# A change to a kernel

A Trainium2 kernel in raw Bass. Each change is traced through the code before it is run; then its result is given, and at the end why.

## The inputs

From the reference program:

~~~python
D_MODEL = 1024
BATCH = 1
SEQ = 2048
DEPTH = 2
MIX_WIDTH = D_MODEL
BRANCH = MIX_WIDTH // 2
GLA_HEADS = 4
GLA_DK = BRANCH // 2 // GLA_HEADS
GLA_DV = BRANCH // GLA_HEADS
GLA_RANK = 16
GLA_TAU = 16.0
GLA_CHUNK = 64
SGU_GROUPS = 4
SGU_CHUNK = 128
SGU_CH = BRANCH // SGU_GROUPS
RET_HEADS = 4
RET_DK = BRANCH // 2 // RET_HEADS
RET_DV = BRANCH // RET_HEADS
RET_CHUNK = 128
ROPE_BASE = 10000.0
POOL_WINDOWS = (2, 4, 8, 16)
POOL_CH = BRANCH // len(POOL_WINDOWS)
DN_ALPHA = (2 * DEPTH) ** 0.25
DN_BETA = (8 * DEPTH) ** -0.25
LN_EPS = 1e-5
EVEN_SIZES = (GLA_HEADS * GLA_DK, GLA_HEADS * GLA_DK, BRANCH, BRANCH, GLA_RANK,
              BRANCH, BRANCH, BRANCH)
ODD_SIZES = (RET_HEADS * RET_DK, RET_HEADS * RET_DK, BRANCH, BRANCH,
             BRANCH, BRANCH)
DEPTH_2 = 1
H_A = 4
DK_A = 128
DV_A = 128
W_A = H_A * DV_A
CONV_W = 4
CHUNK = 64
H_B = 4
R_KV = 128
DV_B = 128
W_B = H_B * DV_B
H_IDX = 8
D_IDX = 64
TOPK_MAX = 256
Q_BLOCK = 128
N_BUCKETS = 32
def setup_inputs(seed=0):
    out = dict(first_inputs(seed))
    for name, value in second_inputs(seed + 1).items():
        if name != "x":
            out[name + "_2"] = value
    return out
def setup_inputs(seed=0):
    import zlib
    import numpy as np
    out = dict(_drawn_inputs(seed))
    spreads = {}
    factors = {'l0_w_a2': 3.321,
     'l0_b_a': 7.945,
     'l0_gla_norm_g': 3.48,
     'l0_sgu_ln_g': 8.0,
     'l0_sgu_ln_b': 8.0,
     'l0_b_s': 5.332,
     'l1_ret_norm_g': 3.554,
     'l1_pool_scale': 7.653,
     'b_ada_2': 4.463,
     'g_gdn_2': 14.971,
     'g_kv_2': 8.0,
     'rel_bias_2': 5.045,
     'g_post_2': 3.889}
    for name, (base, spread) in spreads.items():
        noise = np.random.default_rng([zlib.crc32(name.encode()), seed]).standard_normal(out[name].shape)
        drawn = base * np.exp(spread * noise) if base else spread * noise
        out[name] = __import__('jax').numpy.asarray(drawn.astype(out[name].dtype))
    for name, factor in factors.items():
        out[name] = (out[name] * factor).astype(out[name].dtype)
    return out
~~~

## The kernel

This version passes the check below. Parts that the changes do not touch are left out, as marked.

~~~python
import math
from contextlib import ExitStack
import numpy as np
import concourse.bass as bass
from concourse import mybir
F32 = mybir.dt.float32
BF16 = mybir.dt.bfloat16
I32 = mybir.dt.int32
ALU = mybir.AluOpType
ACT = mybir.ActivationFunctionType
AX = mybir.AxisListType
P = 128
SEQ, D = 2048, 1024
BLOCKS = SEQ // P
KT = D // P
# ... lines 16 to 23 left out
    def __init__(self, sem, per=1):
        self.sem, self.per, self.first = sem, per, 0
# ... lines 26 to 28 left out
    def inc(self):
        return self.sem, 1
    def upto(self, i, k=None):
        return self.sem, i * self.per + (self.per if k is None else k) + self.first
# ... lines 33 to 48 left out
        self.eng, self.sem, self.count = eng, sem, 0
    def inc(self):
        self.count += 1
        return self.sem, 1
    def settle(self):
        self.eng.wait_ge(self.sem, self.count)
# ... lines 55 to 59 left out
    def __init__(self, r, p, last=False):
        self.r, self.p, self.i, self.last = r, p, 2 * r + p, last
        self.q = 1 - p
class Ahead:
    def __init__(self, sem, name, W_in, weights, parts, rows=None, xb=None):
        wv = weights.rearrange("(k p) n -> p k n", p=P)
        self.W_in, self.parts, self.rows, self.xb = W_in, [[(W_in[:, :, to:to + n], wv[:, :, a:a + n]) for to, a, n in part]
                                                           for part in parts], rows, xb
        self.w_loaded = [Signal(sem(f"{name}_w_in{n}")) for n in range(len(parts))]
        self.x_in = [Signal(sem(f"{name}_x_in{n}")) for n in range(2)]
# ... lines 70 to 78 left out
    def load_rows(self, eng, n):
        eng.dma_start(self.xb[:, n, :], self.rows[n * P:(n + 1) * P, :]).then_inc(self.x_in[n].sem, 16)
# ... lines 81 to 89 left out
class Turned:
    def __init__(self, sem, hT, stored):
        self.hT, self.stored, self.h_in = hT, stored, Signal(sem("s_h_in"))
    def load(self, eng, i):
        eng.dma_start(self.hT[:], self.stored[i]).then_inc(self.h_in.sem, 16)
class Modulation:
    def __init__(self, sem, arena, parts, pre):
        at = KT * DELTA_W
        self.parts, self.rows, self.pre, self.pre_d = parts, arena[:, at:at + 3 * D], arena[:, at + 3 * D:at + 4 * D], pre
        assert at + 4 * D <= ODD_TABLES
        self.loaded, self.gates_loaded, self.made = (Signal(sem("mod_" + n)) for n in ("loaded", "gates_loaded", "made"))
        self.banks = []
    def load(self, eng, a, b, loaded):
        eng.dma_start(self.rows[:, a:b], self.parts[:, a:b]).then_inc(loaded.sem, 16)
    def sums(self, pe, ones):
        pe.wait_ge(self.loaded.sem, 32)
        for bank, n in zip(self.banks, (2, 3, 0, 1)):
            pe.matmul(bank[:], ones, self.rows[:, n * 512:(n + 1) * 512], start=True, stop=True).then_inc(*self.made.inc())
    def load_pre(self, eng):
        eng.dma_start(self.pre, self.pre_d).then_inc(self.loaded.sem, 16)
class Carve:
    def __init__(self, ap, at):
        self.ap, self.at = ap, at
    def __call__(self, *shape):
        n = math.prod(shape)
        t, self.at = self.ap[:, self.at:self.at + n], self.at + n
        assert self.at <= self.ap.shape[1]
# ... lines 117 to 119 left out
class Streamed:
    def __init__(self, sem, name, take, width, weights, places, rows, xb, units):
        self.n = n = width // 8
        w = [take(KT, 2 * n) for _ in range(2)]
# ... lines 124 to 130 left out
        self.rows, self.xb, self.units, self.rest = rows, xb, units, take
        self.wv, self.places = weights.rearrange("(k p) n -> p k n", p=P), places
        self.w_in = [[Signal(sem(f"{name}_w_in{g}{h}")) for h in range(2)] for g in range(4)]
        self.x_in = [Signal(sem(f"{name}_x_in{p}")) for p in range(2)]
# ... lines 135 to 145 left out
    def load_rows(self, eng, r):
        for p in range(2):
            eng.dma_start(self.xb[:, p, :], self.rows[bass.ds(r * (2 * P) + p * P, P), :]).then_inc(self.x_in[p].sem, 16)
    def turn(self, pe, banks, r, ident, free=None):
        for j in range(4):
            p, half = j // 2, j % 2
            if half == 0:
                pe.wait_ge(self.x_in[p].sem, 16 * r + 16)
            if free is not None and j >= 2:
                pe.wait_ge(*free[j - 2])
            for k in range(4):
                t = 4 * half + k
                m = pe.transpose(banks[j][:, k * P:(k + 1) * P], self.xb[:, p, t * P:(t + 1) * P], ident[:])
            m.then_inc(*self.turned.inc())
    def product(self, pe, bank, r, g, k):
# ... lines 161 to 187 left out
        rows = (self.a11, self.s2, self.a12, self.s3, self.s1, self.a22, self.s4)[k]
        cols = (self.w11[t], self.t2, self.w21[t], self.t3, self.t1[t], self.t4[t], self.w22[t])[k]
        for kk in range(4):
            m = pe.matmul(bank[(g + k) % 2][:, 0:self.n], rows[:, kk * P:(kk + 1) * P], cols[:, kk, :],
# ... lines 192 to 262 left out
        self.i, self.last = 2 * self.r + p, last_pair and p == 1
# ... lines 264 to 289 left out
def even_layer(nc, x, ident_d, w_a2, b_a, gla_g, sgu_g, sgu_b, w_s, b_s, w_out, ln_g, ln_b, consts, x_next,
               own, xb, ident, ahead, angles):
    chunk_d, causal_d, tril_d = consts
    O_QK, O_V, O_ALR, O_USV, O_GA, O_GB = 0, 512, 1024, 1040, 2064, 2576
    with ExitStack() as ctx:
        sem = ctx.enter_context(Semaphores(nc, "e_"))
        def sb(name, shape, dt=F32):
            return ctx.enter_context(nc.sbuf_tensor("e_" + name, shape, dt))
        def sig(name, per=1):
            return Signal(sem(name), per)
        beside = own.rest
        W_out = sb("w_out", [P, KT, D])
# ... lines 302 to 327 left out
        S = sb("S", [P, 2, P])
# ... lines 329 to 331 left out
        catT, cat = gt, gl
# ... lines 333 to 339 left out
        lnst = sb("lnst", [P, 2, 6])
        lnmv = sb("lnmv", [P, 2])
        lnrs = sb("lnrs", [P, 1])
        bank = [ctx.enter_context(nc.psum_tensor(f"e_ps{n}", [P, 512], F32)) for n in range(8)]
        zk, bTp, qkTp, scp, Up, op = bank[2], bank[3], bank[4], bank[5], bank[6], bank[7]
# ... lines 345 to 351 stand in the diff
        alr_made, alr_ready = sig("alr_made"), sig("alr_ready")
        z_made, lse_ready, la_ready = sig("z_made"), sig("lse"), sig("la_ready")
        decay_made, decay_ready = sig("decay_made"), sig("decay_ready", 3)
        qkT_made, qkd_ready, kst_ready = sig("qkT_made"), sig("qkd_ready"), sig("kst_ready")
# ... lines 356 to 364 left out
        y_made, r_ready, lnmv_ready, lnrs_ready, lnn_ready, out_ready = (
            sig("y_made"), sig("r_ready"), sig("lnmv"), sig("lnrs"), sig("lnn"), sig("out_ready"))
        orders = {n: sem("order_" + n) for n in ("act", "dve", "pool")}
        started = [s.start() for s in (r_ready, kst_ready, y_made, stored)]
# ... lines 369 to 376 left out
        def _(sp):
# ... lines 378 to 383 left out
            with nc.allow_non_contiguous_dma(reason="small tables"):
# ... lines 385 to 394 left out
            def residual(i):
                sp.wait_ge(*catT_made.upto(i))
                sp.dma_start(cat[:], x[bass.ds(i * P, P), :]).then_inc(resid_in.sem, 16)
            def store(i):
                sp.wait_ge(*out_ready.upto(i))
                sp.dma_start(x_next[bass.ds(i * P, P), :], cat[:]).then_inc(stored.sem, 16)
# ... lines 401 to 425 left out
            sp.wait_ge(stored.sem, 16 * (BLOCKS - 4) + 1)
# ... lines 427 to 429 left out
            sp.wait_ge(stored.sem, 16 * BLOCKS + 1)
        @block.tensor
        def _(pe):
# ... lines 433 to 441 left out
            pe.wait_ge(*setup.upto(0))
            pe.wait_ge(*ws_ready.upto(0))
            def body(b):
# ... lines 445 to 504 left out
                for half, ready in enumerate((oa_ready, cb_ready)):
                    pe.wait_ge(*ready.upto(i))
                    for k in range(4):
                        t = 4 * half + k
                        m = pe.transpose((qkTp, scp)[half][:, k * P:(k + 1) * P], cat[:, t * P:(t + 1) * P], ident[:])
                    m.then_inc(*catT_made.inc())
                    if not b.last:
                        fill(1)
                pe.wait_ge(wout_loaded.sem, 16)
                for half in range(2):
                    for k in range(KT):
                        if half == 0 and k % 4 == 0:
# ... lines 517 to 522 stand in the diff
        @block.scalar
        def _(act):
            o = Order(act, orders["act"])
            act.preload_act_table_set(TABLES)
            def sigmoid(dst, src, scale, ready):
# ... lines 528 to 533 left out
            act.wait_ge(*setup.upto(0))
# ... lines 535 to 537 left out
            def body(b):
                i, r, u = b.i, b.r, b.unit
                (one, *at1), (two, *at2), _ = b.groups(own, ahead)
                act.wait_ge(*y_made.before(i))
# ... lines 542 to 556 left out
                act.wait_ge(stored.sem, 16 * i + 1)
                act.activation(gl[:], usv[u], ACT.Square, scale=GELU_A).then_inc(*usq_ready.inc())
# ... lines 559 to 570 left out
                act.activation(sq[:], op[:], ACT.Square).then_inc(*sq_ready.inc())
# ... lines 572 to 587 left out
        def _(dve):
# ... lines 589 to 594 left out
            dve.memset(st6[:], 0.0).then_inc(*setup.inc())
# ... lines 596 to 611 left out
            def body(b):
# ... lines 613 to 655 left out
                for g in range(4):
                    dve.bn_stats(st6[:, g, :], usv[u][:, 512 + g * P:512 + (g + 1) * P]).then_inc(*o.inc())
# ... lines 658 to 675 left out
                dve.wait_ge(stored.sem, 16 * i + 1)
                dve.wait_ge(*rs_ready.upto(i))
                dve.wait_ge(*gate_ready.upto(i))
                for h in range(4):
                    dve.scalar_tensor_tensor(cat[:, h * P:(h + 1) * P], op[:, h * P:(h + 1) * P], rs[:, h:h + 1],
# ... lines 681 to 683 left out
                for g in range(4):
                    dve.scalar_tensor_tensor(cat[:, 512 + g * P:512 + (g + 1) * P], Up[:, g * P:(g + 1) * P], bsT[:, g:g + 1],
                                             usv[u][:, g * P:(g + 1) * P], ALU.add, ALU.mult)\
                       .then_inc(*(ob_ready if g == 3 else o).inc())
                if not b.last:
# ... lines 689 to 702 stand in the diff
                if b.last:
                    two.combine(dve, bank, *at2, 1)
                dve.wait_ge(*lnrs_ready.upto(i))
                dve.tensor_scalar(cat[:], cat[:], lnmv[:, 0:1], lnrs[:, 0:1], ALU.subtract, ALU.mult)\
                   .then_inc(*lnn_ready.inc())
                if b.last:
                    two.combine(dve, bank, *at2, 2)
                    dve.wait_ge(*lnn_ready.upto(i))
                    dve.tensor_tensor(cat[:], cat[:], ln_grow, ALU.mult).then_inc(*o.inc())
                    o.settle()
                    dve.tensor_tensor(cat[:], cat[:], ln_brow, ALU.add).then_inc(*out_ready.inc())
# ... lines 714 to 719 left out
        def _(pool):
            o = Order(pool, orders["pool"])
            pool.wait_ge(loaded.sem, NSMALL)
            def body(b):
# ... lines 724 to 741 left out
                pool.tensor_tensor(cat[:, 512:1024], cat[:, 512:1024], gb[u], ALU.mult).then_inc(*cb_ready.inc())
                if not b.last:
                    pool.wait_ge(*lnn_ready.upto(i))
                    pool.tensor_tensor(cat[:], cat[:], ln_grow, ALU.mult).then_inc(*o.inc())
                    o.settle()
                    pool.tensor_tensor(cat[:], cat[:], ln_brow, ALU.add).then_inc(*out_ready.inc())
# ... lines 748 to 756 left out
def odd_layer(nc, x, angles, c, w_ada, b_ada, ret_g, w_pool, pool_scale, w_out, ln_g, ln_b, consts, x_next, own, arena, xb,
# ... lines 758 to 760 left out
    with ExitStack() as ctx:
        sem = ctx.enter_context(Semaphores(nc, "o_"))
        def sb(name, shape, dt=F32):
            return ctx.enter_context(nc.sbuf_tensor("o_" + name, shape, dt))
        def sig(name, per=1):
            return Signal(sem(name), per)
        beside = Carve(arena, ODD_TABLES)
        W_out = sb("w_out", [P, KT, D])
# ... lines 769 to 785 left out
        scratch = sb("scratch", [P, (KT + 1) * ADA_N])
        ang, red, turns = (scratch[:, 512 * n:512 * n + 512].rearrange("p (b j) -> p b j", b=BLOCKS) for n in range(3))
        ada = scratch[:].rearrange("p (k n) -> p k n", k=KT + 1)
        ada_sum = sb("ada_sum", [P, ADA_N])
        ccol = sb("ccol", [P, KT + 1])
        csig = sb("csig", [P, KT])
# ... lines 792 to 803 left out
        S = sb("S", [P, 2, P])
        pT = sb("pT", [P, 4, P])
        gt = sb("gt", [P, 1024])
        cat = sb("cat", [P, 1024])
        catT, gates_last, cat_last = gt, mod.rows[:, 2 * D:3 * D], trig
# ... lines 809 to 811 left out
        lnst = sb("lnst", [P, 2, 6])
        lnmv = sb("lnmv", [P, 2])
        lnrs = sb("lnrs", [P, 1])
        bank = [ctx.enter_context(nc.psum_tensor(f"o_ps{n}", [P, 512], F32)) for n in range(4)] + mod.banks
        y0, y1, qkTp, scp, Up, op = bank[2], bank[3], bank[4], bank[5], bank[6], bank[7]
        turned = op, scp, bank[0], bank[1]
# ... lines 818 to 824 stand in the diff
        sc_made, probs_ready, U_made, o_made, S_ready = sig("sc_made"), sig("probs"), sig("U_made"), sig("o_made"), sig("S_ready")
        gsig_ready, gate_ready, ones_ready = sig("gsig"), sig("gate"), sig("ones")
        mv_ready, rs_ready, oc_ready = sig("mv"), sig("rs"), sig("oc")
        pT_made, pT_ready, pd_made, od_ready = sig("pT_made"), sig("pT_ready"), sig("pd_made"), sig("od")
        catT_made, catT_ready = sig("catT_made", 2), sig("catT_ready", 2)
        y_made, r_ready, lnmv_ready, lnrs_ready, lnn_ready, out_ready = (
            sig("y_made"), sig("r_ready"), sig("lnmv"), sig("lnrs"), sig("lnn"), sig("out_ready"))
        orders = {n: sem("order_" + n) for n in ("act", "dve", "pool")}
        started = [s.start() for s in (S_ready, catT_ready, r_ready, y_made, qkT_made, rot_ready, stored, ada_made, ada_stored)]
# ... lines 834 to 841 left out
        def _(sp):
            for s in started:
                sp.sem_inc(s, 1)
            with nc.allow_non_contiguous_dma(reason="small tables"):
                for dst, src in small:
                    sp.dma_start(dst, src).then_inc(loaded.sem, 16)
                sp.dma_start(ccol[:, 0:KT], c.rearrange("(k p) -> p k", p=P)).then_inc(c_loaded.sem, 16)
            sp.dma_start(W_out[:], w_out.rearrange("(k p) n -> p k n", p=P)).then_inc(wout_loaded.sem, 16)
            sp.wait_ge(*setup.upto(0))
            def load_ada(i):
                sp.wait_ge(*ada_made.before(i))
                sp.dma_start(ada[:, 0:KT, :], ada_v[:, :, bass.ds(i * ADA_N, ADA_N)]).then_inc(ada_in.sem, 16)
                sp.dma_start(ada[0:1, KT, :], b_ada[bass.ds(i * ADA_N, ADA_N)].unsqueeze(0)).then_inc(ada_in.sem, 16)
# ... lines 855 to 857 left out
            def body(b, rows=True):
# ... lines 859 to 864 left out
                if b.p == 0 and rows:
                    sp.wait_ge(*own.turned.upto(r + 1))
                    own.load_rows(sp, r + 2)
                if not b.last:
                    load_residual(i, cat)
# ... lines 870 to 872 left out
                if b.p == 1 and rows:
# ... lines 874 to 891 left out
                sp.dma_start(x_next[bass.ds(i * P, P), :], (cat_last if b.last else cat)[:]).then_inc(stored.sem, 16)
# ... lines 893 to 896 left out
            for p in range(2):
                body(PairBlk(BLOCKS // 4 - 1, 0, p), rows=False)
            sp.wait_ge(stored.sem, 16 * (BLOCKS - 2) + 1)
            for n in range(2):
                ahead.load_rows(sp, n)
            for p in range(2):
                body(PairBlk(BLOCKS // 4 - 1, 1, p, last_pair=True), rows=False)
            sp.wait_ge(stored.sem, 16 * BLOCKS + 1)
        @block.tensor
        def _(pe):
# ... lines 907 to 930 left out
            def body(b):
# ... lines 932 to 983 left out
                for half, ready in ((1, od_ready), (0, oc_ready)):
                    pe.wait_ge(*ready.upto(i))
                    for k in range(4):
                        t = 4 * half + k
                        m = pe.transpose((qkTp, scp)[half][:, k * P:(k + 1) * P], (cat_last if b.last else cat)[:, t * P:(t + 1) * P],
# ... lines 989 to 992 left out
                    pe.wait_ge(wout_loaded.sem, 16)
                for half in range(2):
                    for n, k in enumerate((4, 5, 6, 7, 0, 1, 2, 3)):
                        if half == 0 and n % 4 == 0:
# ... lines 997 to 1002 stand in the diff
                    mod.sums(pe, kst[:, 0:P])
            over_pairs(pe, body, alone=True)
        @block.scalar
        def _(act):
# ... lines 1007 to 1015 left out
            act.wait_ge(*tables.upto(0, 2))
            act.activation(sin, red, ACT.Sin).then_inc(*o.inc())
            o.settle()
            act.activation(cos, turns, ACT.Sin).then_inc(*setup.inc())
            act.wait_ge(*setup.upto(0))
            act.preload_act_table_set(TABLES)
            act.wait_ge(c_loaded.sem, 16)
            sigmoid(csig[:], ccol[:, 0:KT], -1.0, csig_ready)
# ... lines 1024 to 1037 left out
            def body(b):
                i, r, u = b.i, b.r, b.unit
                (one, *at1), (two, *at2), _ = b.groups(own, None)
                if not b.last:
                    act.wait_ge(*y_made.before(i))
# ... lines 1043 to 1057 left out
                if b.last_pair and not b.last:
# ... lines 1059 to 1062 left out
                    act.wait_ge(*y_made.upto(i))
# ... lines 1064 to 1071 left out
        def _(dve):
# ... lines 1073 to 1075 left out
            dve.memset(scratch[:, KT * ADA_N:], 0.0).then_inc(*o.inc())
# ... lines 1077 to 1097 left out
            reduce(red[:], 0.0, tables, 0)
# ... lines 1099 to 1101 left out
            dve.memset(ccol[:, KT:KT + 1], 1.0).then_inc(*o.inc())
            own.sum_weights(dve, 0, 0, 3, 3)
            own.combine(dve, bank, 0, 0, 3, 1)
            reduce(turns[:], 0.25, tables, 2)
# ... lines 1106 to 1108 left out
            dve.wait_ge(*setup.upto(0))
# ... lines 1110 to 1138 left out
            def head_stats(i):
                dve.wait_ge(*o_made.upto(i))
                for g in range(4):
                    dve.bn_stats(st6[:, g, :], op[:, g * P:(g + 1) * P]).then_inc(*o.inc())
# ... lines 1143 to 1161 left out
            def body(b):
# ... lines 1163 to 1169 left out
                if not b.last:
# ... lines 1171 to 1201 left out
                    dve.wait_ge(stored.sem, 16 * i + 1)
                    gate_pooled(i, u, cat)
                    if not tail:
                        update_state(i)
                    gate_heads(i, u, cat)
# ... lines 1207 to 1214 left out
                if b.first:
                    dve.wait_ge(*csig_ready.upto(0))
                    dve.tensor_tensor(ccol[:, 0:KT], csig[:], ccol[:, 0:KT], ALU.mult).then_inc(*c_ready.inc())
                    dve.wait_ge(*c_ready.upto(0))
                dve.wait_ge(ada_in.sem, 32 * i + 32)
                dve.tensor_tensor(ada, ada, spread(ccol[:], ADA_N), ALU.mult).then_inc(*o.inc())
                o.settle()
# ... lines 1222 to 1239 stand in the diff
                if not b.last_pair:
                    turn_next(i + 1, (u + 1) % 4, 4 * b.r + (6 if b.p else 3))
                dve.wait_ge(*lnrs_ready.upto(i))
                dve.tensor_scalar(rows[:], rows[:], lnmv[:, 0:1], lnrs[:, 0:1], ALU.subtract, ALU.mult)\
                   .then_inc(*lnn_ready.inc())
                if b.last:
                    dve.wait_ge(*lnn_ready.upto(i))
                    dve.tensor_tensor(rows[:], rows[:], ln_grow[:], ALU.mult).then_inc(*o.inc())
                    o.settle()
                    dve.wait_ge(*out_ready.upto(i - 1))
                    dve.tensor_tensor(rows[:], rows[:], ln_brow[:], ALU.add).then_inc(*out_ready.inc())
# ... lines 1251 to 1255 left out
        def _(pool):
            o = Order(pool, orders["pool"])
            pool.wait_ge(loaded.sem, NSMALL)
            pool.wait_ge(*setup.upto(0))
# ... lines 1260 to 1275 left out
            def body(b):
                i, u = b.i, b.unit
                if not b.last:
# ... lines 1279 to 1289 left out
                    pool.tensor_tensor(cat[:], cat[:], ln_grow[:], ALU.mult).then_inc(*o.inc())
                    o.settle()
                    pool.tensor_tensor(cat[:], cat[:], ln_brow[:], ALU.add).then_inc(*out_ready.inc())
# ... lines 1293 to 1299 left out
QKV, DELTA_W = 1536, 2056
ZH = 260
def delta_layer(nc, x, mod, conv_w, a_log, dt_bias, g_gdn, g_post, consts, gate_row,
                hT_out, oa_out, own, arena, xb, ident, hT, nxt):
    seg_d, big_d, lev_d = consts
    WA = DELTA_W
    with ExitStack() as ctx:
        sem = ctx.enter_context(Semaphores(nc, "d_"))
        def sb(name, shape, dt=F32):
            return ctx.enter_context(nc.sbuf_tensor("d_" + name, shape, dt))
        def sig(name, per=1):
            return Signal(sem(name), per)
        W_in, beside = own.W_in, Carve(arena, KT * WA)
        assert beside(3 * D).shape == mod.rows.shape and beside(D).shape == mod.pre.shape
# ... lines 1314 to 1366 left out
        S = sb("S", [P, 4, P])
# ... lines 1368 to 1376 left out
        bank = [ctx.enter_context(nc.psum_tensor(f"d_ps{n}", [P, 512], F32)) for n in range(4)] + mod.banks
# ... lines 1378 to 1381 left out
        x_in = own.x_in
        h_stored, oa_stored, setup = sig("h_stored"), sig("oa_stored"), sig("setup")
# ... lines 1384 to 1403 left out
        def over_pipeline(eng, body):
            def at(r, p):
# ... lines 1406 to 1409 left out
            for i in range(BLOCKS):
                body(at(i // 2, i % 2))
# ... lines 1412 to 1418 left out
        def _(sp):
            for s in started:
                sp.sem_inc(s, 1)
            with nc.allow_non_contiguous_dma(reason="small tables"):
                for dst, src in small:
                    sp.dma_start(dst, src).then_inc(loaded.sem, 16)
            for i in range(3):
                sp.wait_ge(*hs_ready.upto(i))
                sp.dma_start(xb[:, i % 2, :], x[(i + 2) * P:(i + 3) * P, :]).then_inc(x_in[i % 2].sem, 16)
# ... lines 1428 to 1430 left out
            def body(b):
                if b.i == BLOCKS - 2:
# ... lines 1433 to 1436 left out
                    with nc.allow_non_contiguous_dma(reason="small tables"):
# ... lines 1438 to 1449 left out
                if not b.last5:
                    sp.wait_ge(*hs_ready.upto(b.i + 3))
                    sp.dma_start(xb[:, b.q, :], x[bass.ds(b.i * P + 5 * P, P), :]).then_inc(x_in[b.q].sem, 16)
# ... lines 1453 to 1458 left out
        def _(pe):
# ... lines 1460 to 1462 left out
            for n in (4, 5):
                pe.matmul(bank[n - 2][:], ones[:], mod.rows[:, n * 512:(n + 1) * 512], start=True, stop=True).then_inc(*gates_made.inc())
# ... lines 1465 to 1472 left out
            def project(i, n, halves=(0, 1)):
# ... lines 1474 to 1479 left out
                if c < 3:
                    for k in range(4 * halves[0], 4 * halves[-1] + 4):
                        m = pe.matmul(bank[c % 2][:, t * P:(t + 1) * P], W_in[:, k, (4 * c + t) * P:(4 * c + t + 1) * P],
                                      hT[:, k * P:(k + 1) * P], start=(k == 0), stop=(k == KT - 1))
                else:
                    a = QKV + (c - 3) * ZH
                    for k in range(4 * t + 2 * halves[0], 4 * t + 2 * halves[-1] + 2):
                        m = pe.matmul(bank[c % 2][:, 0:ZH], hT[:, k * P:(k + 1) * P], W_in[:, k, a:a + ZH],
                                      start=(k == 0), stop=(k == KT - 1))
# ... lines 1489 to 1530 left out
            pe.wait_ge(*setup.upto(0))
# ... lines 1532 to 1537 left out
            def next_bias_sums():
                pe.wait_ge(*nxt.tables())
# ... lines 1540 to 1651 left out
        def _(act):
# ... lines 1653 to 1661 left out
            def norm_x(p):
                act.activation(hb[:], xb[:, p, :], ACT.Square, accum_out=xss[:]).then_inc(*o.inc())
# ... lines 1664 to 1716 left out
            def square_qk(i):
                act.wait_ge(*rows_made.upto(i))
                for n in range(2):
                    act.activation(sg[:, 4 * n:4 * n + 4, :], by_head[(4, 6)[n]], ACT.Square)\
# ... lines 1721 to 1729 left out
            def prepare_x(i):
                act.wait_ge(x_in[i % 2].sem, 16 * (i // 2) + 16)
# ... lines 1732 to 1761 left out
            def body(b):
# ... lines 1763 to 1769 left out
                for s in range(5):
# ... lines 1771 to 1780 left out
                    if s == 1 and not b.last3:
                        act.wait_ge(x_in[q].sem, 16 * (b.r + p) + 32)
# ... lines 1783 to 1811 left out
                act.activation(osq[:], by_head[7], ACT.Square).then_inc(*osq_ready.inc())
# ... lines 1813 to 1829 left out
        def _(dve):
# ... lines 1831 to 1841 left out
            def make_h(i, p):
                dve.wait_ge(*hT_made.before(i))
                dve.wait_ge(*xss_ready.upto(i))
                dve.scalar_tensor_tensor(hb[:], xb[:, p, :], xrs[:, 0:1], scale_row[:], ALU.mult, ALU.mult)\
# ... lines 1846 to 1915 left out
            dve.tensor_scalar_mul(eal[:], eal[:], -1.0).then_inc(*setup.inc())
# ... lines 1917 to 1925 left out
            def body(b):
# ... lines 1927 to 1965 left out
                if i == BLOCKS - 2:
                    dve.wait_ge(*nxt.tables())
# ... lines 1968 to 2052 left out
def mix_goal(n, scores):
    return min(2 * KT, EARLY_MIX - (EARLY_MIX - 2 * KT) * n // mixed_by(scores))
# ... lines 2055 to 2058 left out
        self.sem, self.counts, self.first = sem, counts, 0
    def upto(self, i, k=None):
        return self.sem, sum(self.counts[:i]) + (self.counts[i] if k is None else k)
class SparseIn:
    def __init__(self, sem, arena, ahead, h_first, rows, g_kv, rel_bias, consts, bias, late, bias_scratch):
        flip_d, late_d, onehot_d = consts
        self.ahead, self.W_in, self.h_first = ahead, ahead.W_in, h_first
        self.hT, self.second, self.bias, self.late, self.scratch = h_first.hT, rows[:, 0, :], bias, late, bias_scratch
        beside = Carve(arena, KT * SPARSE_W)
# ... lines 2068 to 2089 left out
    def tables(self):
# ... lines 2091 to 2101 left out
    def product(self, pe, banks, i, c, tiles):
# ... lines 2103 to 2117 left out
        for t in tiles:
            if c == 3:
                for k in (2 * t, 2 * t + 1):
                    m = pe.matmul(out_[:], source[:, k * P:(k + 1) * P], self.W_in[:, k, O_Z:O_Z + 512],
                                  start=(k == 0), stop=(k == KT - 1))
            elif c == 1 and t == 1:
                for k in range(KT):
                    m = pe.matmul(out_[:, P:2 * P + IDX_HEADS], source[:, k * P:(k + 1) * P],
                                  self.W_in[:, k, O_CKV:O_CKV + P + IDX_HEADS], start=(k == 0), stop=(k == KT - 1))
            else:
                a = (O_IQ, O_IK, O_QB)[c] + t * P
                for k in range(KT):
                    m = pe.matmul(out_[:, t * P:(t + 1) * P], self.W_in[:, k, a:a + P], source[:, k * P:(k + 1) * P],
                                  start=(k == 0), stop=(k == KT - 1))
# ... lines 2132 to 2136 left out
    def keep(self, act, o, banks, i, c, eps, iqT=None):
# ... lines 2138 to 2141 left out
        elif c == 1:
# ... lines 2143 to 2147 left out
            act.activation(self.csq, self.ckv, ACT.Square, accum_out=self.css).then_inc(*self.proj_ready.inc())
# ... lines 2149 to 2178 left out
def sparse_layer(nc, x, w_uv, w_out, consts, gate_row, oa_in, out, own, rows, ident):
    iota_d, halves_d = consts
    with ExitStack() as ctx:
        sem = ctx.enter_context(Semaphores(nc, "s_"))
        def sb(name, shape, dt=F32):
            return ctx.enter_context(nc.sbuf_tensor("s_" + name, shape, dt))
        def sig(name, per=1):
            return Signal(sem(name), per)
        W_out = sb("w_out", [P, KT, D])
# ... lines 2188 to 2190 left out
        Lg = sb("Lg", [P, 2, SEQ])
# ... lines 2192 to 2194 left out
        cat, xb = rows[:, 0, :], rows[:, 1, :]
# ... lines 2196 to 2225 left out
        squares = catT
        relu = Lg[:, 1, :].rearrange("p (n c) -> p n c", n=4)
        work, other = Lg[:, 0, :], pT[:].rearrange("p n b t -> p (n b t)")
        bank = [ctx.enter_context(nc.psum_tensor(f"s_ps{n}", [P, 512], F32)) for n in range(8)]
        by_head = [b[:].rearrange("p (h t) -> p h t", h=4) for b in bank]
        LG_BANKS, IDX_BANKS = (2, 3, 4), (2, 3, 5, 4)
        pieces = [len(key_chunks(i)) for i in range(BLOCKS)]
# ... lines 2233 to 2238 stand in the diff
        bad_ready, nbad_made, nbad_ready = (Varied(sem(n), found) for n in ("bad", "nbad_made", "nbad"))
        turn_act, turn_dve = (Varied(sem(n), [3 * f for f in found]) for n in ("turn_act", "turn_dve"))
        eps_ready, selb_ready = sig("eps"), sig("selb")
        chosen, selb_made = (Varied(sem(n), found) for n in ("chosen", "selb_made"))
# ... lines 2243 to 2247 left out
        catT_made, catT_ready, y_made, mss_ready, mrs_ready, mix_ready, out_ready = (
            sig("catT_made", 2), sig("catT", 2), sig("y_made"), sig("mss"), sig("mrs"), sig("mix"), sig("out_ready"))
# ... lines 2250 to 2255 left out
        def _(sp):
            sp.dma_start(cat[:, 0:512], oa_in[0:P, :]).then_inc(oa_in_s.sem, 16)
            sp.dma_start(xb[:], x[0:P, :]).then_inc(x_in.sem, 16)
            with nc.allow_non_contiguous_dma(reason="small tables"):
# ... lines 2260 to 2262 left out
            for i in range(BLOCKS):
                if i + 3 < BLOCKS:
                    sp.wait_ge(*proj_ready.upto(i + 2))
                    own.h_first.load(sp, i + 3)
# ... lines 2267 to 2272 stand in the diff
                    sp.dma_start(cat[:, 0:512], oa_in[(i + 1) * P:(i + 2) * P, :]).then_inc(oa_in_s.sem, 16)
                sp.wait_ge(stored.sem, 16 * (i + 1))
                if i + 1 < BLOCKS:
                    sp.dma_start(xb[:], x[(i + 1) * P:(i + 2) * P, :]).then_inc(x_in.sem, 16)
        @block.tensor
        def _(pe):
# ... lines 2279 to 2284 left out
            def mix(i, first, last, to=6):
                for n in range(first, last):
                    half, k = divmod(n, KT)
                    if not half:
                        pe.wait_ge(*catT_ready.upto(i, 1 + k // 4))
                    m = pe.matmul(bank[to + half][:], catT[:, k * P:(k + 1) * P],
# ... lines 2291 to 2296 stand in the diff
                pe.wait_ge(*ckvr_ready.upto(i))
                pe.wait_ge(*proj_ready.upto(i))
                if i >= FIRST_TOPK:
                    pe.wait_ge(*nbad_ready.upto(i))
# ... lines 2301 to 2311 left out
                def transpose(h, c):
# ... lines 2313 to 2316 left out
                    for t in range(w // P):
                        m = pe.transpose(bank[6 + n % 2][:, t * P:(t + 1) * P], Lg[:, h % 2, a + t * P:a + (t + 1) * P], ident[:])
# ... lines 2319 to 2329 left out
                for h in range(4):
                    if h == 0:
                        project(i + 2, 0, (0, 1, 2))
                        if i and i != HELD + 1:
                            pe.wait_ge(*mix_ready.upto(i - 1))
# ... lines 2335 to 2357 left out
                for half in range(2):
# ... lines 2359 to 2369 left out
                    for k in range(4):
                        t = 4 * half + k
                        m = pe.transpose(bank[2 + half][:, k * P:(k + 1) * P], cat[:, t * P:(t + 1) * P], ident[:])
# ... lines 2373 to 2397 left out
                mixed = 2 * KT if i == HELD else EARLY_MIX
# ... lines 2399 to 2405 left out
                mix(i, mixed, 2 * KT)
        @block.scalar
        def _(act):
# ... lines 2409 to 2416 left out
            def search(j, turn, k):
# ... lines 2418 to 2422 left out
                               accum_out=excess[:]).then_inc(*o.inc())
                o.settle()
                act.activation(above[:], excess[:], ACT.Sign, bias=few[:, 0:1]).then_inc(*o.inc())
                o.settle()
# ... lines 2427 to 2434 stand in the diff
                act.activation(mss[:, 0:1], mss[:, 0:1], ACT.Identity, bias=mss[:, 1:2]).then_inc(*o.inc())
                o.settle()
                act.activation(mrs[:], mss[:, 0:1], ACT.Ln, bias=eps[:, 0:1], scale=1.0 / D).then_inc(*o.inc())
                o.settle()
                act.activation(mrs[:], mrs[:], ACT.Exp, scale=-0.5).then_inc(*mrs_ready.inc())
            act.wait_ge(*eps_ready.upto(0))
            act.wait_ge(*far_ready.upto(0))
            for i in range(BLOCKS):
# ... lines 2443 to 2451 left out
                for h in range(4):
                    act.wait_ge(*mx_ready.upto(i, h + 1))
                    act.activation(Lg[:, h % 2, 0:(i + 1) * P], Lg[:, h % 2, 0:(i + 1) * P], ACT.Exp, bias=mx[:, h:h + 1],
# ... lines 2455 to 2499 left out
        def _(dve):
# ... lines 2501 to 2594 left out
            def mix_rows(i, to=cat, at=6):
                dve.wait_ge(*mrs_ready.upto(i))
                for half in range(2):
                    sl = slice(half * 512, (half + 1) * 512)
                    dve.scalar_tensor_tensor(to[:, sl], bank[at + half][:], mrs[:, 0:1], gate_row[:, sl], ALU.mult, ALU.mult)\
                       .then_inc(*(mix_ready if half else o).inc())
            for i in range(BLOCKS):
                W, n_pieces, j = (i + 1) * P, pieces[i], i + 1
                searched = FIRST_TOPK <= j < BLOCKS
                for h in range(4):
                    lg = Lg[:, h % 2, 0:W]
# ... lines 2606 to 2635 left out
                for h in range(4):
                    dve.scalar_tensor_tensor(cat[:, 512 + h * P:512 + (h + 1) * P], by_head[5][:, h, :], prec[:, h:h + 1],
# ... lines 2638 to 2659 left out
                            dve.scalar_tensor_tensor(dst, relu[:, n % 4, 0:w], weight, dst, ALU.mult, ALU.add)\
                               .then_inc(*relu_used.inc())
                scores = scored[i + 2] if i + 2 < BLOCKS else 0
                weigh(range(scores))
# ... lines 2664 to 2670 stand in the diff
            def ckv_rows(i):
                if i < BLOCKS:
                    own.keep_rows(pool, i)
            def gate(i):
                pool.wait_ge(*zsig_ready.upto(i))
                pool.tensor_tensor(z[:, i % 2, :], z[:, i % 2, :], sgz[:], ALU.mult).then_inc(*gz_ready.inc())
            for i in range(BLOCKS):
                if i != HELD + 1:
                    gate(i)
# ... lines 2680 to 2685 stand in the diff
def shape_constants():
    f = lambda m: np.ascontiguousarray(np.asarray(m).astype(np.float32))
    j = np.arange(P)
    up = j[:, None] <= j[None, :]
# ... lines 2690 to 2692 left out
    half = 32
# ... lines 2694 to 2728 left out
def build(nc, t, out, x1, x2, hT, oa, bias_scratch, mod_parts):
# ... lines 2730 to 2743 left out
    with ExitStack() as ctx:
        sem = ctx.enter_context(Semaphores(nc, "g_"))
# ... lines 2746 to 2749 left out
        arena = sb("arena", [P, KT * EVEN_W])
        xb = sb("xb", [P, 2, D])
        ident = sb("ident", [P, P])
        def weights(n):
            return arena[:, 0:KT * n].rearrange("p (k n) -> p k n", k=KT)
        rows = t["x"].rearrange("a s d -> (a s) d")
        w_last = t["w_in_2"][0]
        even = Streamed(sem, "e", Carve(arena, 0), EVEN_W, t["l0_w_in"], [even_part(g) for g in range(4)], rows, xb, [])
        odd = Streamed(sem, "o", Carve(arena, 0), ODD_W, t["l1_w_in"], [odd_part(g) for g in range(4)], x1, xb, [])
        odd.units += [odd.rest(ODD_W) for _ in range(2)]
        assert odd.rest.at == ODD_TABLES
        delta = Ahead(sem, "d", weights(DELTA_W), w_last,
                      [[(0, 0, 512)], [(512, 512, 512)], [(1024, 1024, 512)], [(QKV, QKV, DELTA_W - QKV)]], x2, xb)
        mod = Modulation(sem, arena, mod_parts, row(t["g_pre_2"][0]))
        sparse = Ahead(sem, "s", weights(SPARSE_W), w_last, SPARSE_PARTS)
        even_layer(nc, rows, t["c_ident"], *layer("l0_", "w_a2 b_a gla_norm_g sgu_ln_g sgu_ln_b w_s b_s w_out ln_g ln_b"),
                   const("chunk causal tril"), x1, even, xb, ident, odd, angles)
        both = ExitStack()
        mod.banks += [both.enter_context(nc.psum_tensor(f"mod_ps{n}", [P, 512], F32)) for n in range(4)]
        odd_layer(nc, x1, angles, *last("c w_ada b_ada"),
                  *layer("l1_", "ret_norm_g w_pool pool_scale w_out ln_g ln_b"),
                  const("dmat winter wstate gammac band"), x2, odd, arena, xb, ident, delta, mod)
        gate_row = sb("gate_row", [P, D])
        turned = sb("hT_in", [P, KT * P])
        bias, late = sb("bias", [P, 4, 2 * P]), sb("late", [P, P])
        nxt = SparseIn(sem, arena, sparse, Turned(sem, turned, hT), xb, t["g_kv_2"][0], t["rel_bias_2"],
                       const("flip late onehot"), bias, late, bias_scratch)
        delta_layer(nc, x2, mod, *last("conv_w a_log dt_bias g_gdn g_post"),
                    const("seg big lev"), gate_row, hT, oa, delta, arena, xb, ident, turned, nxt)
        both.close()
        sparse_layer(nc, x2, *last("w_uv w_out"), const("iota halves"), gate_row, oa,
                     out.rearrange("a s d -> (a s) d"), nxt, xb, ident)
# ... lines 2782 to 2802 left out
~~~

## The check

Each version is built for the chip and then run in the instruction-level simulator with its race detector on. The run must end, and the outputs must be finite and agree with the reference within bounds. A version can fail by a data race, a semaphore race, a deadlock, NaN or inf, wrong values, a read of memory that it has not written, or a refusal by the build. The simulator fills memory that was never written with NaN and refuses most reads of bytes that still belong to an earlier tile.

## Change 1, to the kernel above

~~~diff
--- before.py
+++ after.py
@@ -345,7 +345,7 @@
         Uc = Up[:, 0:256], bTp[:, 256:512]
         turned = op, Up, bank[0], bank[1]
         loaded, ident_loaded, wout_loaded = sig("loaded"), sig("ident"), sig("w_out")
-        stored = sig("stored")
+        stored, half_made = sig("stored"), sig("half_made")
         setup = sig("setup")
         ws_turned, ws_ready = sig("ws_turned"), sig("ws_ready")
         resid_in = sig("resid_in")
@@ -517,6 +517,8 @@
                             pe.wait_ge(*catT_ready.upto(i, 1 + k // 4))
                         m = pe.matmul((zk, bTp)[half][:], catT[:, k * P:(k + 1) * P],
                                       W_out[:, k, half * 512:(half + 1) * 512], start=(k == 0), stop=(k == KT - 1))
+                    if b.last and half == 0:
+                        m.then_inc(*half_made.inc())
                 m.then_inc(*y_made.inc())
                 fill(len(nxt))
             over_pairs(pe, body)
@@ -689,14 +691,20 @@
                     for k in range(3):
                         two.combine(dve, bank, *at2, k + 2)
                         three.sum_weights(dve, *at3, k)
-                dve.wait_ge(*y_made.upto(i))
                 dve.wait_ge(resid_in.sem, 16 * i + 16)
+                if not b.last:
+                    dve.wait_ge(*y_made.upto(i))
                 for half in range(2):
+                    if b.last:
+                        dve.wait_ge(*(y_made.upto(i) if half else half_made.upto(0)))
                     dve.scalar_tensor_tensor(cat[:, half * 512:(half + 1) * 512], cat[:, half * 512:(half + 1) * 512],
                                              ALPHA, (zk, bTp)[half][:], ALU.mult, ALU.add)\
                        .then_inc(*(r_ready if half else o).inc())
+                    if b.last and half == 0:
+                        o.settle()
+                        dve.bn_stats(lnst[:, 0, :], cat[:, 0:512]).then_inc(*o.inc())
                 dve.wait_ge(*r_ready.upto(i))
-                for half in range(2):
+                for half in range(1 if b.last else 0, 2):
                     dve.bn_stats(lnst[:, half, :], cat[:, half * 512:(half + 1) * 512]).then_inc(*o.inc())
                 o.settle()
                 dve.bn_aggr(lnmv[:], lnst[:].rearrange("p a b -> p (a b)")).then_inc(*lnmv_ready.inc())
@@ -818,7 +826,7 @@
         loaded, wout_loaded = sig("loaded"), sig("w_out")
         ada_in, ada_made, ada_stored, c_loaded, csig_ready, c_ready = (
             sig("ada_in"), sig("ada_made"), sig("ada_stored"), sig("c_loaded"), sig("csig"), sig("c_ready"))
-        stored, setup, tables = sig("stored"), sig("setup"), sig("tables", 2)
+        stored, half_made, setup, tables = sig("stored"), sig("half_made"), sig("setup"), sig("tables", 2)
         resid_in = sig("resid_in")
         rot_ready, qkT_made, qk_ready, kst_ready = sig("rot"), sig("qkT_made"), sig("qk_ready"), sig("kst")
         rot_part = sig("rot_part")
@@ -997,6 +1005,8 @@
                             pe.wait_ge(*catT_ready.upto(i, 1 + n // 4))
                         m = pe.matmul((y0, y1)[half][:], catT[:, k * P:(k + 1) * P],
                                       W_out[:, k, half * 512:(half + 1) * 512], start=(n == 0), stop=(n == KT - 1))
+                    if b.last and half == 0:
+                        m.then_inc(*half_made.inc())
                 m.then_inc(*y_made.inc())
                 if b.last:
                     pe.wait_ge(*ones_ready.upto(0))
@@ -1222,18 +1232,24 @@
                 dve.wait_ge(ada_stored.sem, 16 * i + 1)
                 dve.tensor_reduce(ada_sum[:], ada.rearrange("p k n -> p n k"), AX.X, ALU.add).then_inc(*ada_made.inc())
                 rows = cat_last if b.last else cat
-                dve.wait_ge(*y_made.upto(i))
                 dve.wait_ge(resid_in.sem, 16 * i + 16)
+                if not b.last:
+                    dve.wait_ge(*y_made.upto(i))
                 for half in range(2):
+                    if b.last:
+                        dve.wait_ge(*(y_made.upto(i) if half else half_made.upto(0)))
                     dve.scalar_tensor_tensor(rows[:, half * 512:(half + 1) * 512], rows[:, half * 512:(half + 1) * 512],
                                              ALPHA, (y0, y1)[half][:], ALU.mult, ALU.add)\
                        .then_inc(*(r_ready if half else o).inc())
+                    if b.last and half == 0:
+                        o.settle()
+                        dve.bn_stats(lnst[:, 0, :], rows[:, 0:512]).then_inc(*o.inc())
                 if tail:
                     head_stats(i + 1)
                     gate_pooled(i + 1, u + 1, cat_last)
                     gate_heads(i + 1, u + 1, cat_last)
                 dve.wait_ge(*r_ready.upto(i))
-                for half in range(2):
+                for half in range(1 if b.last else 0, 2):
                     dve.bn_stats(lnst[:, half, :], rows[:, half * 512:(half + 1) * 512]).then_inc(*o.inc())
                 o.settle()
                 dve.bn_aggr(lnmv[:], lnst[:].rearrange("p a b -> p (a b)")).then_inc(*lnmv_ready.inc())
@@ -2233,6 +2249,7 @@
         scored = [8 * n if i >= FIRST_TOPK else 0 for i, n in enumerate(pieces)]
         loaded, wout_loaded = sig("loaded"), sig("w_out")
         x_in, oa_in_s, stored = sig("x_in"), sig("oa_in"), sig("stored")
+        half_made, last_ready = sig("half_made"), sig("last_ready", 2)
         proj_ready, ckvr_ready, cT_ready = own.proj_ready, own.ckvr_ready, own.cT_ready
         idx_made, relu_ready, relu_used = (Varied(sem(n), scored) for n in ("idx_made", "relu", "relu_used"))
         found = [1 if i >= FIRST_TOPK else 0 for i in range(BLOCKS)]
@@ -2267,6 +2284,13 @@
                 if i == HELD:
                     sp.wait_ge(*catT_made.upto(i))
                     sp.dma_start(cat[:, 0:512], oa_in[(i + 1) * P:(i + 2) * P, :]).then_inc(oa_in_s.sem, 16)
+                if i == BLOCKS - 1:
+                    for half in range(2):
+                        sl = slice(half * 512, (half + 1) * 512)
+                        sp.wait_ge(*last_ready.upto(0, half + 1))
+                        sp.dma_start(out[i * P:(i + 1) * P, sl], xb[:, sl]).then_inc(stored.sem, 16)
+                    sp.wait_ge(stored.sem, 16 * (BLOCKS + 1))
+                    break
                 sp.wait_ge(*out_ready.upto(i))
                 sp.dma_start(out[i * P:(i + 1) * P, :], xb[:]).then_inc(stored.sem, 16)
                 if i + 1 < BLOCKS and i != HELD:
@@ -2291,6 +2315,8 @@
                                   W_out[:, k, half * 512:(half + 1) * 512], start=(k == 0), stop=(k == KT - 1))
                     if n == 2 * KT - 1:
                         m.then_inc(*y_made.inc())
+                    if n == KT - 1 and i == BLOCKS - 1:
+                        m.then_inc(*half_made.inc())
             for i in range(BLOCKS):
                 n_pieces = pieces[i]
                 pe.wait_ge(*cT_ready.upto(min(i + 1, BLOCKS - 1)))
@@ -2427,8 +2453,11 @@
                 act.activation(nmid[:], above[:], ACT.Identity, scale=nsteps[:, n + 1:n + 2], bias=nmid[:, 0:1])\
                    .then_inc(*(turn_dve if k + 1 == SHARES[turn][1] else o).inc())
             def root_rows(i, at):
-                act.wait_ge(*y_made.upto(i))
+                if i < BLOCKS - 1:
+                    act.wait_ge(*y_made.upto(i))
                 for half in range(2):
+                    if i == BLOCKS - 1:
+                        act.wait_ge(*(y_made.upto(i) if half else half_made.upto(0)))
                     act.activation(squares[:, half * 512:(half + 1) * 512], bank[at + half][:], ACT.Square,
                                    accum_out=mss[:, half:half + 1]).then_inc(*(mss_ready if half else o).inc())
                 act.wait_ge(*mss_ready.upto(i))
@@ -2664,7 +2693,15 @@
                 if scores:
                     dve.wait_ge(*relu_used.upto(i + 2))
                 if j == BLOCKS:
+                    dve.wait_ge(x_in.sem, 16 * i + 16)
                     mix_rows(i)
+                    for half in range(2):
+                        sl = slice(half * 512, (half + 1) * 512)
+                        if half:
+                            dve.wait_ge(*mix_ready.upto(i))
+                        else:
+                            o.settle()
+                        dve.tensor_tensor(xb[:, sl], xb[:, sl], cat[:, sl], ALU.add).then_inc(*last_ready.inc())
                 o.end_block()
         @block.gpsimd
         def _(pool):
@@ -2680,6 +2717,8 @@
                 ckv_rows(i + 2)
                 if i == HELD:
                     gate(i + 1)
+                if i == BLOCKS - 1:
+                    break
                 pool.wait_ge(*mix_ready.upto(i))
                 pool.wait_ge(x_in.sem, 16 * i + 16)
                 pool.tensor_tensor(xb[:], xb[:], (own.hT if i == HELD else cat)[:], ALU.add).then_inc(*out_ready.inc())
~~~

### Trace

1. Hunks in order.
- Even layer, signals: adds `half_made` beside `stored`.
- Even tensor: last block, the half 0 final matmul (bank `zk` = bank[2]) increments `half_made`.
- Even vector: last block waits `half_made` for half 0 and `y_made` for half 1, and runs `bn_stats` into `lnst[:, 0, :]` between them.
- Odd signals, tensor, vector: the same, on `y0`/`y1` = bank[2]/bank[3] and `rows` = `cat_last`.
- Sparse signals: `half_made` and `last_ready` (per 2).
- Sparse sync: at i = 15, two half-row stores of `xb`, a final wait on `stored`, then `break`.
- Sparse tensor: `mix` at n = 7, i = 15 increments `half_made`.
- Sparse scalar: `root_rows` at i = 15 waits `half_made` for half 0, `y_made` for half 1; it reads bank[at+half] and writes `squares` and `mss`.
- Sparse vector: at j = 16 it adds `cat` into `xb` by halves.
- Sparse gpsimd: `break` at i = 15 before the add.

2. Even tensor and vector. `half_made` has per 1 and is not in `started`, so `upto(0)` is value 1. It is incremented only under `b.last and half == 0`, once. Matmul k = 7 of half 0 carries the increment, and matmuls complete in program order, so `zk` is complete at value 1. Is a bank conflict possible when DVE reads bank[2] while PE writes half 1? Half 1 goes to `bTp` = bank[3], a different bank. The PSUM rule in the Trainium skill concerns the same bank and quadrant, so this does not collide.

3. Does DVE's early write to `cat[:, 0:512]` meet a PE read? In the even layer `catT, cat = gt, gl`, so the output matmuls read `gt`, while DVE writes `gl`. The transposes that read `cat` ended before `catT_made`, and the residual load waits `sp.wait_ge(*catT_made.upto(i))`; DVE waits `resid_in.sem, 16 * i + 16`, which is 256 at i = 15. Reordering that wait before the `y_made` wait loses nothing. No overlap exists here.

4. Early `bn_stats`. Is its input complete? The half 0 `scalar_tensor_tensor` increments `o`, then `o.settle()` waits the count, then `bn_stats` reads `cat[:, 0:512]`. Its output `lnst[:, 0, :]` was last read by block 14's `bn_aggr`, whose `lnmv_ready` feeds the chain to `lnrs_ready`, on which DVE waited in block 14. Half 1 stays behind `r_ready`. Then `range(1, 2)` adds the second `bn_stats`, and `o.settle()` covers both before `bn_aggr`. The total of `o` increments stays three (one stt, two bn_stats), so the count holds.

5. Odd layer. The loop order there is n over k = 4..7, 0..3, and the last m of half 0 is n = 7, so `half_made` marks a finished `y0`. `catT` = `gt` and `rows` = `cat_last` = `trig` are separate buffers. The `tail` branch sits between the two parts, but it handles block i + 1, so it is not in the last block. The printed lines give no fault; the residual load for the last block is in omitted lines.

6. Sparse stores. `stored` reaches 16 * 15 = 240 after blocks 0..14, each waited by `16 * (i + 1)`. At i = 15 two stores add 32, giving 272 = 16 * 17, which is the wait `16 * (BLOCKS + 1)`. Two DMAs share the semaphore, but only their full sum is waited for. `last_ready.upto(0, half + 1)` gives 1 and 2, met by DVE's two increments.

7. Sparse vector add. Is `xb` loaded? `dve.wait_ge(x_in.sem, 16 * i + 16)` is 256; loads number 16, each increment 16. Is `cat` ready? Half 0 of `mix_rows` increments `o`, and `o.settle()` waits for it; half 1 increments `mix_ready`, waited before the second add. Gpsimd's add is skipped by `break`, so there is no second writer of `xb`. Operands are fp32 SBUF, legal on VectorE.

8. Sparse scalar, at i = 15. The old line `act.wait_ge(*y_made.upto(i))` stood before both halves; y_made comes at n = 2 * KT - 1 = 15. Now half 0 waits only for `half_made`, at n = 7. The PSUM side: ACT reads bank[at], PE writes bank[at + 1] for n = 8..15, distinct banks, so no conflict. What of the SBUF output? The activation writes `squares[:, 0:512]`, and the setup has `squares = catT`.

9. Who reads `catT` then? `mix` does: `m = pe.matmul(bank[to + half][:], catT[:, k * P:(k + 1) * P], ...)` with `half, k = divmod(n, KT)`. For n = 8, k = 0 reads columns 0..127; n = 9, 10, 11 read columns up to 511; n = 12..15 read 512..1023. So half 1 rereads the whole of `catT`, including the very columns 0..511 that ACT overwrites with squares of the half 0 product.

10. Does anything order n = 8..11 before the write? ACT passes at `half_made` = 1, which n = 7 raises. The next PE event after n = 11 is `y_made` at n = 15, and ACT waits for that only before half 1. The `catT_ready` wait in `mix` runs towards PE, so it cannot hold ACT back after n = 7. The `mix` split (`mixed` early, then `mix(i, mixed, 2 * KT)`) only changes when the matmuls issue; n = 8 follows n = 7 in all cases. Engines are independent and synchronise only through semaphores, as the overview of the Trainium skill states, so nothing holds the write. The call site of `root_rows` is omitted, but a wait there that covers n = 11 could come only through `y_made` or something downstream of it, which would make the new waits pointless.

11. Half 1 of `root_rows` writes columns 512..1023 after `y_made`, so it is ordered. The race is confined to columns 0..511 of block 15, write by ScalarE against read by TensorE.

12. Weighing. Even, odd, store and DVE changes close in the printed lines. The moved `y_made` wait also protected `catT` as the scratch output of Square, and splitting it leaves ACT's write to `catT[:, 0:512]` unordered with matmuls n = 8..11. Wrong values could follow, but the race detector should report the unordered accesses first. Forecast: a data race.

Verdict before the run: it fails with a data race (chance of passing: 4 in 100).

### Result

The version failed with a data race.

~~~text
RaceCondition: Single-core race (core 0)
WRITE(arena) without proper synchronization with prior op READ(arena) which is PE instruction #12556, but this WRITE is only synchronized with PE instructions through #12555.
Prior Instruction I-24306 :  PE Matmult out=[dt.float32@s_ps7_set:[[512, 128], [1, 512]]] in=[dt.float32@s_w_out_set+512:[[8192, 128], [1, 512]], dt.float32@arena_set+22592:[[24704, 128], [1, 128]]] start_tensor_calc=True stop_tensor_calc=False tile_size=(128, 128) tile_position=(0, 0) 
Current Instruction I-26918 : ACT Activation wait:S[s_half_made]>=1 out=[dt.float32@arena_set+22592:[[24704, 128], [1, 512]], dt.float32@s_mss_set:[[2, 128], [1, 1]]] in=[dt.float32@s_ps6_set:[[512, 128], [1, 512]], 0, 1, 0] func=ActivationFunctionType.Square  update:S[s_order_act]++1
~~~

## Trying a fix

Steps 8 to 10 found this. The prior read, PE #12556, is `mix` at n = 8 into s_ps7; ACT's Square of s_ps6, released by s_half_made, is ordered only through #12555, n = 7. Both name arena offset 22592, the start of `catT`, which is also `squares`.

~~~diff
--- before.py
+++ after.py
@@ -2459,5 +2459,7 @@
                     if i == BLOCKS - 1:
                         act.wait_ge(*(y_made.upto(i) if half else half_made.upto(0)))
-                    act.activation(squares[:, half * 512:(half + 1) * 512], bank[at + half][:], ACT.Square,
+                    early = i == BLOCKS - 1 and half == 0
+                    scratch = Lg[:, 0, 0:512] if early else squares[:, half * 512:(half + 1) * 512]
+                    act.activation(scratch, bank[at + half][:], ACT.Square,
                                    accum_out=mss[:, half:half + 1]).then_inc(*(mss_ready if half else o).inc())
                 act.wait_ge(*mss_ready.upto(i))
~~~

The early Square now writes `Lg[:, 0, 0:512]`, and matmuls n = 8 to 11 keep `catT`. In block 15 head 2 is the last to use that plane, and its transposes precede n = 7, so `half_made` covers them. No tile or count is added. The likely remaining risks are a left-out late access to `Lg` and a later fault in the new stores, whose counts add up to 272. Chance of passing: 88 in 100.

The patched version passed the check.

The run confirms that moving the half 0 scratch output to `Lg[:, 0, 0:512]` satisfies the check; the patched version was not run on a chip. The patch cures the fault: ScalarE no longer writes what TensorE still reads. It adds no wait and gives up no part of the change. No run tested the other hunks alone. That no left-out line uses this plane of `Lg` late rests on the passing run.

## Why change 1 failed

Before the change, `act.wait_ge(*y_made.upto(i))` stood in front of both halves of `root_rows`. All 16 matmuls had therefore finished before ScalarE used `catT` as scratch.

The rule is the Trainium skill's: engines order only through semaphores, and unsynchronised access to the same memory is a real hazard. A chip could therefore multiply squares into the second half (not run).

The trace in hindsight. The cause was right, and the deciding steps 8 to 10 hold.

Step 10 left the omitted call site of `root_rows` open; the message settles it, since the activation is not ordered after the read at n = 8. Step 5 rested partly on an omitted residual load for the odd layer's last block; the patched version keeps those hunks and passes, so the check accepts them together. No second fault showed.

To carry over. When a wait on a whole product is split by halves, check every buffer the early consumer writes, scratch outputs included, against the operands that the remaining matmuls still read, and not only the PSUM bank being consumed.
